# A change to a kernel

A Trainium2 kernel in Tile for eight cores. Each change is traced through the code before it is run; then its result is given, and at the end why.

## The inputs

From the reference program:

~~~python
D_MODEL = 1024
BATCH = 1
SEQ = 512
DEPTH = 2
GRID_W = 64
NA_HEADS = 8
NA_HEAD_DIM = 64
NA_WIN_ROWS = 8
NA_WIN_COLS = 16
NA_WIDTH = NA_HEADS * NA_HEAD_DIM
MLA_HEADS = 8
MLA_Q_RANK = 384
MLA_KV_RANK = 256
MLA_NOPE_DIM = 64
MLA_ROPE_DIM = 32
MLA_V_DIM = 64
MLA_WIDTH = MLA_HEADS * MLA_V_DIM
ROPE_BASE = 10000.0
Q_BLOCK = 128
N_EXPERTS = 16
EC_CAPACITY = 2
EXPERT_FF = 1024
PLE_DIM = 256
RMS_EPS = 1e-6
IN_SPLITS = [NA_WIDTH, NA_WIDTH, NA_WIDTH, MLA_Q_RANK, MLA_KV_RANK, MLA_ROPE_DIM, D_MODEL, D_MODEL]
IN_COLS = sum(IN_SPLITS)
IN_CUTS = [int(c) for c in np.cumsum(IN_SPLITS)[:-1]]
kernel_name = "hybrid_na_mla_ec_moe_encoder"
_drawn_inputs = setup_float32
def setup_float32(seed: int = 0) -> dict:
    key = jax.random.key(0)
    ks = jax.random.split(key, 24)
    def nrm(k, shape, scale):
        return jax.random.normal(k, shape, jnp.float32) * scale
    def gain(k, shape):
        return 1.0 + 0.01 * jax.random.normal(k, shape, jnp.float32)
    L, D = DEPTH, D_MODEL
    return {
        "x": nrm(ks[0], (BATCH, SEQ, D), 1.0),
        "p": nrm(ks[1], (DEPTH, BATCH, SEQ, PLE_DIM), 1.0),
        "norm_mix": gain(ks[2], (L, D)),
        "w_in": nrm(ks[3], (L, D, IN_COLS), D ** -0.5),
        "na_rpb": nrm(ks[4], (L, NA_HEADS, 2 * NA_WIN_ROWS - 1, 2 * NA_WIN_COLS - 1), 0.02),
        "mla_q_norm": gain(ks[5], (L, MLA_Q_RANK)),
        "mla_wq_up": nrm(ks[6], (L, MLA_Q_RANK, MLA_HEADS * (MLA_NOPE_DIM + MLA_ROPE_DIM)), MLA_Q_RANK ** -0.5),
        "mla_kv_norm": gain(ks[7], (L, MLA_KV_RANK)),
        "mla_wkv_up": nrm(ks[8], (L, MLA_KV_RANK, MLA_HEADS * (MLA_NOPE_DIM + MLA_V_DIM)), MLA_KV_RANK ** -0.5),
        "w_na_o": nrm(ks[9], (L, NA_WIDTH, D), NA_WIDTH ** -0.5),
        "w_mla_o": nrm(ks[10], (L, MLA_WIDTH, D), MLA_WIDTH ** -0.5),
        "w_out": nrm(ks[11], (L, D, D), D ** -0.5),
        "norm_moe": gain(ks[12], (L, D)),
        "w_router": nrm(ks[13], (L, D, N_EXPERTS), D ** -0.5),
        "moe_w1": nrm(ks[14], (L, N_EXPERTS, D, EXPERT_FF), D ** -0.5),
        "moe_w3": nrm(ks[15], (L, N_EXPERTS, D, EXPERT_FF), D ** -0.5),
        "moe_w2": nrm(ks[16], (L, N_EXPERTS, EXPERT_FF, D), EXPERT_FF ** -0.5),
        "norm_ple": gain(ks[17], (L, D)),
        "ple_gate_w": nrm(ks[18], (L, D, D), D ** -0.5),
        "ple_w": nrm(ks[19], (L, PLE_DIM, D), PLE_DIM ** -0.5),
        "norm_final": gain(ks[20], (D,)),
    }
def setup_float32(seed=0):
    import zlib
    import numpy as np
    out = dict(_drawn_inputs(seed))
    spreads = {}
    factors = {'norm_mix': 8.0,
     'na_rpb': 8.0,
     'mla_q_norm': 8.0,
     'mla_kv_norm': 8.0,
     'norm_moe': 4.176,
     'norm_ple': 185.445,
     'norm_final': 200.0}
    for name, (base, spread) in spreads.items():
        noise = np.random.default_rng([zlib.crc32(name.encode()), seed]).standard_normal(out[name].shape)
        drawn = base * np.exp(spread * noise) if base else spread * noise
        out[name] = __import__('jax').numpy.asarray(drawn.astype(out[name].dtype))
    for name, factor in factors.items():
        out[name] = (out[name] * factor).astype(out[name].dtype)
    return out
def setup_inputs():
    return {k: jnp.asarray(v).astype(jnp.bfloat16) for k, v in setup_float32(0).items()}
~~~

## The kernel

This version passes the check below. Parts that the changes do not touch are left out, as marked.

~~~python
import numpy as np
import ml_dtypes
import concourse.bass as bass
from concourse import mybir
BF = mybir.dt.bfloat16
F16 = mybir.dt.float16
F32 = mybir.dt.float32
A = mybir.AluOpType
AF = mybir.ActivationFunctionType
AX = mybir.AxisListType
CORES = ("core_a", "core_b", "hbm")
GROUP = [list(range(8))]
NEG = -30000.0
EPS = 1e-6
NT2 = 18
NW = 8
PIECES = ((0, 4), (4, 2), (6, 2))
E = mybir.EngineType
def input_shard_spec():
    return {
        "x": (None, CORES, None),
        "p": (None, None, CORES, None),
        "na_rpb": (None, CORES, None, None),
        "moe_w1": (None, CORES, None, None),
        "moe_w3": (None, CORES, None, None),
        "moe_w2": (None, CORES, None, None),
    }
def _win_start(c):
    return int(np.clip(c - 8, 0, 48))
BLK_START = [0, 8, 24, 32]
KIND_OF_BLK = [0, 1, 1, 2]
KIND_DELTA = [0, -8, -16]
def _tables():
# ... lines 34 to 40 left out
    mask = np.zeros((128, 3, 8, 32), np.float32)
    for kind, j in ((0, 0), (1, 1), (2, 3)):
        for qc in range(16):
            col = 16 * j + qc
            s = _win_start(col)
            for kc in range(32):
                kcol = BLK_START[j] + kc
                if not (s <= kcol < s + 16):
                    for qr in range(8):
                        mask[qr * 16 + qc, kind, :, kc] = NEG
    t["mask"] = mask.reshape(128, 768).astype(ml_dtypes.bfloat16)
    e = np.zeros((120, 2, 8, 8, 16), np.float32)
    for dr in range(15):
        for i in range(8):
            for ch in range(2):
                qc = 15 - (ch * 8 + i)
                for kr in range(8):
                    qr = kr + 7 - dr
                    if 0 <= qr < 8:
                        e[dr * 8 + i, ch, kr, qr, qc] = 1.0
    t["onehot"] = e.reshape(120, 2048).astype(ml_dtypes.bfloat16)
    freqs = 1.0 / (10000.0 ** (np.arange(0, 16, 2, dtype=np.float32) / np.float32(16)))
    rope = np.zeros((8, 32, 2, 64), np.float32)
    for row in range(8):
        for d in range(32):
            half, dd = d // 16, d % 16
            f = np.float32(freqs[dd % 8])
            pos = np.full(64, row, np.float32) if half == 0 else np.arange(64, dtype=np.float32)
            ang = (pos * f).astype(np.float32)
            rope[row, d, 0] = np.cos(ang)
            rope[row, d, 1] = np.sin(ang) * (-1.0 if dd < 8 else 1.0)
    t["rope"] = np.tile(rope, (1, 4, 1, 1))
    return t
def kernel(tc, ins, outs):
    nc = tc.nc
    tabs = _tables()
    dram = {k: nc.inline_tensor(v, name="tab_" + k) for k, v in tabs.items()}
    pid = nc.sync.partition_id()
    rpb_pad = nc.dram_tensor("rpb_pad", [2, 15, 64], BF, kind="Internal")
    out = outs[0]
    with tc.sbuf_pool(name="const", bufs=1) as cp, tc.sbuf_pool(name="wts", bufs=1) as wp, \
            tc.sbuf_pool(name="work", bufs=1) as sp, tc.psum_pool(name="ps", bufs=8) as pp, \
            tc.manual_schedule(engines={E.PE, E.Activation, E.DVE, E.Pool, E.SP}):
        def psum():
            return pp.tile([128, 512], F32, name="bank", tag="bank", bufs=7)
        def psum1():
            return pp.tile([128, 512], F32, name="gbank", tag="gbank", bufs=1)
        def t2(name, shape=(128, 8, 64), dt=F32):
            return sp.tile(list(shape), dt, name=name, tag="t2", bufs=NT2)
        ident = cp.tile([128, 128], F32, name="ident")
        identb = cp.tile([128, 128], BF, name="identb")
        identh = cp.tile([128, 128], F16, name="identh")
        misc = cp.tile([128, 128], F32, name="misc")
        thr = cp.tile([128, 15, 64], BF, name="thr")
        rope = cp.tile([128, 2, 64], F32, name="rope")
        ones = cp.tile([128, 128], F32, name="ones")
        bones = cp.tile([128, 128], F32, name="bones")
        id2 = cp.tile([128, 64], BF, name="id2")
# ... lines 99 to 102 left out
        g32 = cp.tile([128, 66], F32, name="g32")
        eps2 = cp.tile([64, 2], F32, name="eps2")
        mhalf = cp.tile([64, 2], F32, name="mhalf")
        wrout = cp.tile([128, 2, 8, 16], BF, name="wrout")
        rpbs = cp.tile([15, 2, 64], BF, name="rpbs")
        bias_t = [cp.tile([128, 3, 256], BF, name=f"bias{i}") for i in range(2)]
        gatew = cp.tile([1, 8], F32, name="gatew")
        nc.sync.dma_start(out=x_tok[:], in_=ins["x"][0, :, :])
        nc.scalar.dma_start(out=identb[:], in_=dram["identb"][:, :])
        nc.sync.dma_start(out=grow0[0:16, :], in_=ins["norm_mix"].rearrange("l (k p) -> (l k) p", p=128))
        nc.scalar.dma_start(out=grow0[16:22, :], in_=ins["mla_q_norm"].rearrange("l (k p) -> (l k) p", p=128))
        nc.scalar.dma_start(out=grow0[22:26, :], in_=ins["mla_kv_norm"].rearrange("l (k p) -> (l k) p", p=128))
        nc.sync.dma_start(out=ident[:], in_=dram["ident"][:, :])
        nc.vector.memset(ones[:], 1.0)
        nc.scalar.activation(gatew[0:1, 4:8], ones[0:1, 0:4], AF.Exp)
        gate_ins = [None]
        def gated(d):
            if gate_ins[0] is not None:
                tc.add_manual_dep(d.ins, gate_ins[0], mybir.DependencyInfo(mybir.DependencyClass.Sync, mybir.DependencyReason.DATA), reason="pace")
        def wchunk(name, src, tag="w", bufs=NW, shape=(128, 8, 512)):
            t = wp.tile(list(shape), BF, name=name, tag=tag, bufs=bufs)
            gated(nc.sync.dma_start(out=t[:], in_=src))
            return t
        W = [{}, {}]
        def kp(ap):
            return ap.rearrange("(k p) c -> p k c", p=128)
        def load_lat(l):
            w = W[l]
            win = kp(ins["w_in"][l])
            w["lat"] = wp.tile([128, 8, 704], BF, name=f"wlat{l}", tag="wlat", bufs=1)
            gated(nc.sync.dma_start(out=w["lat"][:, :, 0:672], in_=win[:, :, 1536:2208]))
        def load_up(l):
            w = W[l]
            up = wp.tile([128, 4352], BF, name=f"wup{l}", tag="wup", bufs=1)
            w["qup"] = up[:, 0:2304].rearrange("p (k c) -> p k c", k=3)
            w["kvup"] = up[:, 2304:4352].rearrange("p (k c) -> p k c", k=2)
            gated(nc.sync.dma_start(out=w["qup"], in_=kp(ins["mla_wq_up"][l])))
        def load_kvup(l):
            gated(nc.sync.dma_start(out=W[l]["kvup"], in_=kp(ins["mla_wkv_up"][l])))
        def load_nq(l):
            win = kp(ins["w_in"][l])
            W[l]["h"] = wp.tile([128, 8, 512], BF, name=f"wh{l}", tag="wh", bufs=1)
            for i, o in enumerate((0, 1024, 512)):
                gated(nc.sync.dma_start(out=W[l]["h"][:, :, 64 * i:64 * i + 64], in_=win[:, :, bass.ds(pid * 64 + o, 64)]))
        def load_g(l):
            win = kp(ins["w_in"][l])
            for i in range(2):
                gated(nc.sync.dma_start(out=W[l]["h"][:, :, 192 + 128 * i:320 + 128 * i], in_=win[:, :, bass.ds(pid * 128 + 2208 + 1024 * i, 128)]))
        def load_o(l):
            W[l]["oa"] = wchunk(f"woa{l}", kp(ins["w_na_o"][l]), shape=(128, 4, 1024))
            W[l]["ob"] = wchunk(f"wob{l}", kp(ins["w_mla_o"][l]), shape=(128, 4, 1024))
        def load_out(l, i):
            W[l].setdefault("out", []).append(wchunk(f"wout{l}_{i}", kp(ins["w_out"][l])[:, :, 512 * i:512 * i + 512]))
        def load_moe(l, e, names):
            d = W[l].setdefault(f"moe{e}", {})
            for n in names:
                src = kp(ins["moe_" + n][l, e])
                d[n] = [wchunk(f"{n}_{l}_{e}_{i}", src[:, :, 512 * i:512 * i + 512]) for i in range(2)]
        def load_w3(l, e, i):
            src = kp(ins["moe_w3"][l, e])
            W[l][f"moe{e}"].setdefault("w3", []).append(wchunk(f"w3_{l}_{e}_{i}", src[:, :, 512 * i:512 * i + 512]))
        def load_w2(l):
            W[l]["pw"] = []
            for k in range(2):
                t = t2(f"pw{l}_{k}", (128, 1024), BF)
                gated(nc.sync.dma_start(out=t[:], in_=ins["ple_w"][l, 128 * k:128 * k + 128, :]))
                W[l]["pw"].append(t)
            for e, i in ((0, 0), (1, 0), (0, 1), (1, 1)):
                src = kp(ins["moe_w2"][l, e])
                tag, bufs = {(0, 0): ("wlat", 1), (1, 0): ("wup", 1), (0, 1): ("wh", 1)}.get((e, i), ("w", NW))
                W[l][f"moe{e}"].setdefault("w2", []).append(wchunk(f"w2_{l}_{e}_{i}", src[:, :, 512 * i:512 * i + 512], tag=tag, bufs=bufs))
        def load_ple(l):
            src = kp(ins["ple_gate_w"][l])
            W[l]["pg"] = [wchunk(f"pg{l}_{i}", src[:, :, 512 * i:512 * i + 512]) for i in range(2)]
        nc.vector.memset(rpbs[:], 0.0)
        load_lat(0)
        load_nq(0)
        load_up(0)
        nc.sync.dma_start(out=rope[:], in_=dram["rope"][bass.ds(pid, 1), :, :, :].rearrange("o d t c -> (o d) t c"))
        nc.sync.dma_start(out=rpbs[:, :, 16:47], in_=ins["na_rpb"][:, 0, :, :].rearrange("l a b -> a l b"))
        nc.sync.dma_start(out=rpb_pad[:, :, :].rearrange("l a b -> a l b"), in_=rpbs[:])
        gts = []
        mask = t2("mask", (128, 3, 256), BF)
        onehot = [t2(f"onehot{i}", (120, 8, 128), BF) for i in range(2)]
        def load_consts():
            for ch in range(2):
                gated(nc.sync.dma_start(out=onehot[ch][:], in_=dram["onehot"][:, 1024 * ch:1024 * ch + 1024].rearrange("p (b c) -> p b c", b=8)))
            for l in range(2):
                gt = sp.tile([120, 2, 48], BF, name="gt", tag="gt", bufs=2)
                for ch in range(2):
                    src = bass.AP(rpb_pad[:, :, :].tensor, l * 960 + ch * 8, [[64, 15], [1, 8], [1, 48]])
                    gated(nc.sync.dma_start(out=gt[:, ch, :], in_=src))
                gts.append(gt)
                if l == 0:
                    gated(nc.sync.dma_start(out=mask[:], in_=dram["mask"][:, :].rearrange("p (a b) -> p a b", a=3)))
        def load_misc():
            for l in range(2):
                gated(nc.sync.dma_start(out=p_tok[:, l, :], in_=ins["p"][l, 0, :, :]))
            gated(nc.sync.dma_start(out=misc[:], in_=dram["misc"][:, :]))
            for l in range(2):
                gated(nc.sync.dma_start(out=wrout[:, l], in_=ins["w_router"][l].rearrange("(k p) e -> p k e", p=128)))
            gated(nc.sync.dma_start(out=grow[0:16, :], in_=ins["norm_moe"].rearrange("l (k p) -> (l k) p", p=128)))
            gated(nc.sync.dma_start(out=grow[16:32, :], in_=ins["norm_ple"].rearrange("l (k p) -> (l k) p", p=128)))
            gated(nc.sync.dma_start(out=grow[32:40, :], in_=ins["norm_final"].rearrange("(k p) -> k p", p=128)))
        nc.vector.memset(mhalf[:], -0.5)
        nc.vector.memset(eps2[:, 0:1], 384.0 * EPS)
        nc.vector.memset(eps2[:, 1:2], 256.0 * EPS)
        nc.vector.memset(bones[:], 0.0)
# ... lines 211 to 216 left out
        warmsrc = cp.tile([128, 512], BF, name="warmsrc")
        nc.gpsimd.memset(warmsrc[:], 0.0)
        def warm(n):
            ps = psum()
            for _ in range(n):
                nc.tensor.matmul(ps[:], identb[:], warmsrc[:], start=True, stop=True)
        def split(src, shape, name, lo=True, scale=None):
            hi = sp.tile(shape, F16, name=name + "_hi", tag=name + "_hi")
            if scale is None:
                nc.scalar.copy(hi[:], src)
            else:
                nc.scalar.mul(hi[:], src, scale)
            if not lo:
                return [hi]
            lw = sp.tile(shape, F16, name=name + "_lo", tag=name + "_lo")
            if scale is None:
                nc.vector.tensor_sub(lw[:], src, hi[:])
            else:
                nc.vector.scalar_tensor_tensor(out=lw[:], in0=src, scalar=scale, in1=hi[:], op0=A.mult, op1=A.subtract)
            return [hi, lw]
        def col_rstd(reds, eps, name, between=None, after=None):
            n = len(reds)
            ps = psum()
            for i, r in enumerate(reds):
                for j, rk_ in enumerate(r):
                    nc.tensor.matmul(ps[0:64, i:i + 1], rk_, ones[:, 0:1], start=(j == 0), stop=(j == len(r) - 1))
            sm = sp.tile([64, n], F32, name="sm" + name, tag=f"sm{n}", bufs=2)
            if n == 1:
                nc.vector.tensor_scalar(out=sm[:], in0=ps[0:64, 0:1], scalar1=eps, scalar2=None, op0=A.add)
            else:
                nc.vector.tensor_tensor(out=sm[:], in0=ps[0:64, 0:n], in1=eps, op=A.add)
            rsd = sp.tile([64, n], F32, name="rsd" + name, tag=f"rsd{n}", bufs=2)
            nc.gpsimd.tensor_tensor(out=rsd[:], in0=sm[:], in1=mhalf[:, 0:n], op=A.pow)
            if between is not None:
                between()
            else:
                warm(2)
            for i in range(n):
                nc.tensor.matmul(ps[:, 64 + 64 * i:128 + 64 * i], rsd[:, i:i + 1].to_broadcast([64, 128]), ident[0:64, 0:64], start=True, stop=True)
            if after is not None:
                after()
            elif between is None:
                warm(2)
            return ps[:, 64:64 + 64 * n]
        HV = (slice(0, 4), slice(4, 8))
        def rms_apply(xt, gain, lo=True, f32=False, after=None, parts=None):
            sq, xg, h = t2("sq"), t2("xg"), t2("h")
            for v in parts or HV:
                nc.scalar.activation(sq[:, v], xt[:, v], AF.Square)
            nc.gpsimd.tensor_tensor(out=xg[:], in0=xt[:], in1=gain.unsqueeze(2).to_broadcast([128, 8, 64]), op=A.mult)
            rs = col_rstd([[sq[:, k, :] for k in range(8)]], 1024.0 * EPS, "n", after=after)
            for v in HV:
                nc.vector.tensor_tensor(out=h[:, v], in0=xg[:, v], in1=rs.unsqueeze(1).to_broadcast([128, 4, 64]), op=A.mult)
            if f32:
                return h
            hi = sp.tile([128, 8, 64], F16, name="h_hi", tag="h_hi")
            for v in HV:
                nc.scalar.copy(hi[:, v], h[:, v])
            if not lo:
                return [hi]
            lw = sp.tile([128, 8, 64], F16, name="h_lo", tag="h_lo")
            for v in HV:
                nc.vector.tensor_sub(lw[:, v], h[:, v], hi[:, v])
            return [hi, lw]
        def accum(ps, pairs):
            n = len(pairs)
            for i, (lt, rt) in enumerate(pairs):
                nc.tensor.matmul(ps, lt, rt, start=(i == 0), stop=(i == n - 1))
        def mark():
            gate_ins[0] = nc.gpsimd.memset(gatew[0:1, 0:1], 0.0).ins.name
        def coll(outs):
            cm = tc.collective(replica_groups=GROUP, shared_outs=outs, sems=len(outs))
            return cm, cm.__enter__()
        def close(cm):
            cm.__exit__(None, None, None)
        xt = sp.tile([128, 8, 64], F32, name="xt0", tag="xt", bufs=2)
        psx = pp.tile([128, 8, 64], BF, name="psx", tag="bank", bufs=7)
# ... lines 294 to 296 left out
        psg = pp.tile([128, 26], BF, name="psg", tag="bank", bufs=7)
        nc.tensor.transpose(psg[:], grow0[:], identb[0:26, 0:26])
        for a, b, sc in ((0, 16, 32.0), (16, 22, float(np.sqrt(384.0))), (22, 26, 16.0)):
            nc.vector.tensor_scalar(out=g32[:, a:b], in0=psg[:, a:b], scalar1=sc, scalar2=None, op0=A.mult)
        def gain(i, l):
            o = (0, 26, 42, 58)[i] + 8 * l
            return g32[:, o:o + 8]
        def prep_kr(l):
            lat = W[l]["lat"]
            krv = lat[:, :, 640:704].rearrange("p k (r g s d) -> p k r g s d", r=2, g=2, s=2)
            for s in range(2):
                nc.gpsimd.tensor_copy(krv[:, :, 1, :, s, :], krv[:, :, 0, :, 1 - s, :])
        def prep_qr(l):
            w = W[l]
            w["qr"] = sp.tile([128, 3, 8, 32], BF, name=f"wqr{l}", tag="wqr")
            qv = w["qup"].rearrange("p k (h c) -> p k h c", h=8)
            for s in range(2):
                for g in range(2):
                    o = 64 + 16 * g + 8 * (1 - s)
                    nc.gpsimd.tensor_copy(w["qr"][:, :, :, 16 * g + 8 * s:16 * g + 8 * s + 8], qv[:, :, :, o:o + 8])
        pT = cp.tile([128, 2, 2, 64], BF, name="pT")
        def bias_mm():
            pss = []
            for kind in range(3):
                ps = psum()
                o = 16 + KIND_DELTA[kind]
                for kr in range(8):
                    accum(ps[:, kr * 32:kr * 32 + 32], [(onehot[ch][:, kr, :], gts[len(bias_ps)][:, ch, o:o + 32]) for ch in range(2)])
                pss.append(ps)
            bias_ps.append(pss)
        def bias_add(l):
            for kind in range(3):
                nc.vector.tensor_add(bias_t[l][:, kind, :], bias_ps[l][kind][:, 0:256], mask[:, kind, :])
        bias_ps = []
        def late_setup():
            psg = pp.tile([128, 40], BF, name="psg", tag="bank", bufs=7)
            nc.tensor.transpose(psg[:], grow[:], identb[0:40, 0:40])
            nc.vector.tensor_scalar(out=g32[:, 26:66], in0=psg[:], scalar1=32.0, scalar2=None, op0=A.mult)
            psp = pp.tile([128, 2, 2, 64], BF, name="psp", tag="bank", bufs=7)
            for l in range(2):
                for k in range(2):
                    nc.tensor.transpose(psp[:, l, k, :], p_tok[:, l, k * 128:(k + 1) * 128], identb[0:64, 0:64])
            nc.vector.tensor_copy(pT[:], psp[:])
            nc.vector.tensor_scalar(out=thr[:, 7, :], in0=misc[:, 64:128], scalar1=-1.2e-38, scalar2=None, op0=A.mult)
        v8 = lambda ap: ap.rearrange("p (h t) -> p h t", h=8)
        for l in range(2):
            w = W[l]
            two = l == 0
            nh = 2 if two else 1
            hall = [sp.tile([128, 8, 8, 64], F16, name=f"hall{q}", tag="e8", bufs=4) for q in range(2)]
            PD = F32 if two else F16
            idp = ident if two else identh
            recv = [t2(f"recv{f}", (128, 8, 64), PD) for f in range(2)]
            cm, cc = coll([hall[0][:], hall[1][:], recv[0][:], recv[1][:]])
# ... lines 351 to 354 left out
            if l == 0:
# ... lines 356 to 358 left out
                prep_kr(0)
            else:
                load_o(1)
                load_out(1, 0)
            def proj(ps, wt, c0, c1):
                accum(ps, [(wt[:, k, c0:c1], t[:, k, :]) for t in hs for k in range(8)])
            send = [t2(f"send{f}", (128, 8, 64), PD) for f in range(2)]
            ps_lat = psum()
# ... lines 367 to 373 left out
            def qv(q):
                for k in range(8):
                    nc.tensor.matmul(ps_qv[:], w["h"][:, k, 0:128], hall[q][:, :, k, :], start=(q == 0 and k == 0), stop=(q == 1 and k == 7))
            lx = t2("lx", (128, 5, 64))
            kt = sp.tile([128, 2, 64], F32, name="kt", tag="kt")
            C, Sn = rope[:, 0:1, :], rope[:, 1:2, :]
            def mid():
                for a, b, o in ((0, 3, 16 + 3 * l), (3, 5, 22 + 2 * l)):
                    nc.vector.tensor_tensor(out=lx[:, a:b], in0=ps_lat[:, a * 64:b * 64].rearrange("p (a b) -> p a b", a=b - a),
                                            in1=g32[:, o:o + b - a].unsqueeze(2).to_broadcast([128, b - a, 64]), op=A.mult)
                for b, (o, cs_) in enumerate(((64, C), (96, Sn))):
                    nc.vector.tensor_tensor(out=kt[64:96, b], in0=ps_kr[o:o + 32, 0:64], in1=cs_[o:o + 32, 0, :], op=A.mult)
                if l == 0:
                    prep_qr(0)
                warm(4)
            lrs = col_rstd([[lsq[:, k, :] for k in range(3)], [lsq[:, k, :] for k in range(3, 5)]], eps2[:], "l", between=mid)
            cc.wait_inc(cc.sems[0], 16, acquire=[hall[0][:]])
# ... lines 391 to 398 left out
            for g in range(2):
                accum(ps_qr[:, g * 64:g * 64 + 64], [(w["qr"][:, k, 4 * g:4 * g + 4, :].rearrange("p a b -> p (a b)"), t[:, k, :]) for t in ls for k in range(3)])
            for hh in range(8):
                accum(ps_mq[0:96, hh * 64:hh * 64 + 64], [(w["qup"][:, k, hh * 96:hh * 96 + 96], t[:, k, :]) for t in ls for k in range(3)])
            for hh in range(8):
                accum(ps_kv[:, hh * 64:hh * 64 + 64], [(w["kvup"][:, k, hh * 128:hh * 128 + 128], t[:, 3 + k, :]) for t in ls for k in range(2)])
            rt = [t2(f"rt{i}") for i in range(2)]
            for j in range(4):
# ... lines 407 to 417 left out
            if l == 0:
# ... lines 419 to 422 left out
                load_moe(0, 0, ("w1",))
            else:
                load_out(1, 1)
                load_moe(1, 0, ("w1",))
# ... lines 427 to 437 left out
            for j in range(4):
                cpy = nc.scalar.copy if j % 2 else nc.vector.tensor_copy
                cpy(vb[j // 2][64:128, j % 2], ps_qv[64:128, :].rearrange("p (r c) -> p r c", r=8)[:, :, BLK_START[j]:BLK_START[j] + 32])
            nc.scalar.copy(kl[:], ps_k[64:128, :])
# ... lines 442 to 445 left out
            tsend = sp.tile([128, 8, 2, 64], F32, name="tsend", tag="e4", bufs=3)
            trecv = sp.tile([128, 2, 8, 64], F32, name="trecv", tag="e4", bufs=3)
            ps_gate = {}
            def gate_mm(steps):
                for st in steps:
                    g, q, k = st // (8 * nh), (st // 8) % nh, st % 8
                    if st % (8 * nh) == 0:
                        ps_gate[g] = psum1()
                    nc.tensor.matmul(ps_gate[g][:], w["h"][:, k, 192 + 128 * g:320 + 128 * g], hall[q][:, :, k, :], start=(st % (8 * nh) == 0), stop=(st % (8 * nh) == 8 * nh - 1))
                    if st % (8 * nh) == 8 * nh - 1:
                        nc.scalar.activation(tsend[:, :, g, :], v8(ps_gate[g][:]), AF.Tanh, scale=0.5)
            S_ps, P_t, R_d, PT_t = {}, {}, {}, {}
            def att_S(i):
                ps = psum()
                S_ps[i] = ps
                if i < 4:
                    nc.tensor.matmul(ps[:, 0:256], qn[:, i].rearrange("p a b -> p (a b)"), kn[:, :, BLK_START[i]:BLK_START[i] + 32], start=True, stop=False)
                    nc.tensor.matmul(ps[:, 0:256], identb[:], bias_t[l][:, KIND_OF_BLK[i], :], start=False, stop=True)
                else:
                    nc.tensor.matmul(ps[:], qm[:, i - 4].rearrange("p a b -> p (a b)"), recv[1][0:96].rearrange("p r c -> p (r c)"), start=True, stop=True)
                n = 256 if i < 4 else 512
                nm = sp.tile([128, 1], F32, name="nm", tag="nm", bufs=6)
                nc.vector.tensor_reduce(out=nm[:], in_=ps[:, 0:n], op=A.max, axis=AX.X, negate=True)
                pt = t2("P", (128, 512), PD)
                den = sp.tile([128, 1], F32, name="den", tag="den", bufs=6)
                nc.scalar.activation(pt[:, 0:n], ps[:, 0:n], AF.Exp, bias=nm[:], scale=1.0, accum_out=den[:])
                rd = sp.tile([128, 1], F32, name="rd", tag="rd", bufs=6)
                P_t[i], R_d[i] = pt, (rd, den)
            def att_T(i):
                n = 256 if i < 4 else 512
                ps_t = pp.tile([128, 512], PD, name="ps_t", tag="bank", bufs=7)
                for c in range(n // 128):
                    nc.tensor.transpose(ps_t[:, c * 128:c * 128 + 128], P_t[i][:, c * 128:c * 128 + 128], idp[:])
                ptt = [t2("PT", (128, 512), F16) for _ in range(nh)]
                nc.vector.reciprocal(R_d[i][0][:], R_d[i][1][:])
                if two:
                    nc.scalar.copy(ptt[0][:, 0:n], ps_t[:, 0:n])
                    nc.vector.tensor_tensor(out=ptt[1][:, 0:n], in0=ps_t[:, 0:n], in1=ptt[0][:, 0:n], op=A.subtract)
                elif i in (0, 2, 6):
                    nc.scalar.copy(ptt[0][:, 0:n], ps_t[:, 0:n])
                else:
                    nc.vector.tensor_copy(ptt[0][:, 0:n], ps_t[:, 0:n])
                PT_t[i] = ptt
            def att_PV(i):
                ps_ov = psum()
                vs, o, n = (vn, 2 * i, 2) if i < 4 else (vm, 0, 4)
                accum(ps_ov[:, 0:64], [(PT_t[i][a][:, c * 128:c * 128 + 128], vs[b][:, o + c, :])
                                       for a, b in ((0, 0), (0, 1), (1, 0)) if max(a, b) < nh for c in range(n)])
                dst = osa[:, i] if i < 4 else osbm[:, i - 4]
                nc.vector.tensor_scalar(out=dst, in0=ps_ov[:, 0:64].unsqueeze(1).to_broadcast([128, 2, 64]), scalar1=R_d[i][0][:], scalar2=None, op0=A.mult)
            s2, osp = {}, {}
            def att_out(n, src):
                ps_ot = psum()
                for j in range(4):
                    nc.tensor.transpose(ps_ot[:, j * 128:j * 128 + 128], src[:, j].rearrange("p a b -> p (a b)"), ident[:])
                s2[n] = t2("send2" + n)
                nc.vector.tensor_copy(s2[n][:].rearrange("p r (j c) -> p r j c", j=4), ps_ot[:].rearrange("p (j r c) -> p r j c", j=4, r=8))
                cc.remote_dma_broadcast_einops(r2[n][:], s2[n][:], remote_sem=cc.sems["ab".index(n)], rearrange="R p S c -> S p R c")
            def o_split(n):
                hi = sp.tile([128, 4, 64], F16, name=f"o{n}_hi", tag=f"o{n}_hi")
# ... lines 506 to 509 left out
                if two:
                    lo = sp.tile([128, 4, 64], F16, name=f"o{n}_lo", tag=f"o{n}_lo")
                    for b in range(2):
                        q_ = slice(64 * b, 64 * b + 64)
                        nc.vector.tensor_sub(lo[q_], rv[q_, :, b, :], hi[q_])
                    res.append(lo)
                return res
            gpos = [0]
            def gates(n):
                gate_mm(range(gpos[0], gpos[0] + n))
                gpos[0] += n
            gates(3 if two else 4)
            if l == 0:
                bias_mm()
                bias_add(0)
                gates(2)
# ... lines 526 to 532 left out
            def v_copy(vs, ps):
                hi = vs[0][:].rearrange("p a b -> p (a b)")
                if two:
                    nc.scalar.copy(hi, ps[:])
                    nc.vector.tensor_tensor(out=vs[1][:].rearrange("p a b -> p (a b)"), in0=ps[:], in1=hi, op=A.subtract)
                else:
                    nc.vector.tensor_copy(hi, ps[:])
            for i in range(4):
                att_S(i)
                gates(2 if two else 1)
                if i == 1:
                    ps_vn = pp.tile([128, 512], PD, name="ps_vn", tag="bank", bufs=7)
                    for j in range(8):
                        nc.tensor.transpose(ps_vn[:, j * 64:j * 64 + 64], vb[j // 4][64:128, (j // 2) % 2, 4 * (j % 2):4 * (j % 2) + 4, :].rearrange("p a b -> p (a b)"), idp[64:128, 64:128])
                    v_copy(vn, ps_vn)
                if i == 2:
                    ps_vm = pp.tile([128, 256], PD, name="ps_vm", tag="bank", bufs=7)
                    for j in range(4):
                        for f in range(2):
                            nc.tensor.transpose(ps_vm[:, j * 64 + 32 * f:j * 64 + 32 * f + 32], recv[f][96:128, 2 * j:2 * j + 2, :].rearrange("p r c -> p (r c)"), idp[96:128, 96:128])
                    v_copy(vm, ps_vm)
            gsteps = (3, 4, 4, 3, 2, 2, 1, 0) if two else (2, 1, 1, 1, 1, 1, 1, 0)
            for i in range(8):
                att_T(i)
                if i + 4 < 8:
                    att_S(i + 4)
                gates(gsteps[i])
                if i:
                    att_PV(i - 1)
                if i == 5:
                    att_out("a", osa)
                if i == 6:
                    cc.remote_dma_broadcast_einops(trecv[:], tsend[:], remote_sem=cc.sems[2], rearrange="R p S g c -> S p g R c")
            att_PV(7)
            att_out("b", osbm)
            mark()
            for i, t in ((0, r2["a"]), (2, trecv), (1, r2["b"])):
                cc.wait_inc(cc.sems[i], 16, acquire=[t[:]])
            close(cm)
            rec_h = [sp.tile([128, 8, 512], F16, name=f"rec_h{q}", tag="e8", bufs=4) for q in range(nh)]
            rec_c = sp.tile([128, 8, 1], F32, name="rec_c", tag="rec_c")
            cm, cc = coll([rec_c[:]] + [t[:] for t in rec_h])
            if l == 0:
                load_moe(0, 0, ("w3",))
                load_moe(0, 1, ("w1",))
            else:
                load_w3(1, 0, 1)
                load_moe(1, 1, ("w1",))
                load_w3(1, 1, 0)
            osp["a"] = o_split("a")
            if l == 0:
                late_setup()
            def y_mm(n, ps, half):
                for m in range(4 * half, 4 * half + 4):
                    accum(ps[:, m * 64:m * 64 + 64], [(w["o" + n][:, k, m * 128:m * 128 + 128], t[:, k, :]) for t in osp[n] for k in range(4)])
            ps_y = psum()
            for half in range(2):
# ... lines 590 to 593 left out
            ms = [sp.tile([128, 512], F16, name=f"m_{q}", tag=f"m_{q}") for q in range(2 if two else 1)]
            ps_y = [psum(), psum()]
            for half in range(2):
# ... lines 597 to 600 left out
                nc.scalar.mul(ms[0][:, c], mg[:, c], 0.5)
                if two:
                    nc.vector.scalar_tensor_tensor(out=ms[1][:, c], in0=mg[:, c], scalar=0.5, in1=ms[0][:, c], op0=A.mult, op1=A.subtract)
            x1 = sp.tile([128, 8, 64], F32, name="x1", tag="xt", bufs=2)
            ps_x = [psum(), psum()]
            for kh in range(2):
                for m in range(8):
                    c0 = (m % 4) * 128
                    pr = [(t, k) for t in ms for k in range(4 * kh, 4 * kh + 4)]
                    for i, (t, k) in enumerate(pr):
                        nc.tensor.matmul(ps_x[m // 4][:, c0 // 2:c0 // 2 + 64], w["out"][m // 4][:, k, c0:c0 + 128], t[:, k * 64:k * 64 + 64],
                                         start=(kh == 0 and i == 0 and m % 4 == 0), stop=(kh == 1 and i == len(pr) - 1 and m % 4 == 3))
            for q_, v in enumerate(HV):
                nc.vector.tensor_tensor(out=x1[:, v], in0=xt[:, v], in1=ps_x[q_][:, 0:256].rearrange("p (k t) -> p k t", k=4), op=A.add)
            h2s = rms_apply(x1, gain(1, l), after=bias_mm if two else None)
            ps_r = psum()
            pr = [(t, k) for t in h2s for k in range(8)]
# ... lines 618 to 620 left out
            rm = sp.tile([128, 1], F32, name="rm", tag="rm")
            nc.vector.tensor_reduce(out=rm[:], in_=ps_r[:, 0:16], op=A.max, axis=AX.X, negate=True)
            re = sp.tile([128, 16], F32, name="re", tag="re")
            rsum = sp.tile([128, 1], F32, name="rsum", tag="rsum")
            nc.scalar.activation(re[:], ps_r[:, 0:16], AF.Exp, bias=rm[:], scale=1.0, accum_out=rsum[:])
            rr = sp.tile([128, 1], F32, name="rr", tag="rr")
# ... lines 627 to 629 left out
            for q in range(nh):
                ps = psum()
                for k in range(4):
                    for b in (0, 64):
                        nc.tensor.matmul(ps[b:b + 64, k * 128:k * 128 + 128], h2s[q][:, k + b // 16, :], identh[:], start=True, stop=True)
                ps_h.append(ps)
            nc.scalar.copy(send_h[:, 0, :], ps_h[0][:])
            ac = sp.tile([128, 8, 1], F32, name="ac", tag="ac")
            nc.vector.tensor_scalar(out=ac[0:64, :, 0], in0=re[0:64, 0:16:2], scalar1=rr[0:64], scalar2=None, op0=A.mult)
            nc.vector.tensor_scalar(out=ac[64:128, :, 0], in0=re[64:128, 1:16:2], scalar1=rr[64:128], scalar2=None, op0=A.mult)
            if two:
                nc.vector.tensor_copy(send_h[:, 1, :], ps_h[1][:])
            cc.remote_dma_broadcast_einops(rec_c[:], ac[:], remote_sem=cc.sems[0], rearrange="R p S c -> S p R c")
            for q in range(nh):
                cc.remote_dma_broadcast_einops(rec_h[q][:], send_h[:, q, :], remote_sem=cc.sems[1 + q], repeat="R p f -> S p R f")
            mark()
            cc.wait_inc(cc.sems[0], 16, acquire=[rec_c[:]])
            cm1, cc1 = cm, cc
            if l == 0:
                load_w3(0, 1, 0)
                load_w3(0, 1, 1)
                load_w2(0)
                load_ple(0)
            else:
                load_w3(1, 1, 1)
                load_w2(1)
                load_ple(1)
            rs_ = [sp.tile([128, 8 * nh * 4 * 64], F16, name=f"rs{i}", tag="e8", bufs=4) for i in range(4)]
            def pieces(a, b):
                vs = [a[:].rearrange("p (r h m c) -> p r h m c", r=8, h=nh, m=4)]
                for i in range(2):
                    vs.append(b[:, i * 1024 * nh:(i + 1) * 1024 * nh].rearrange("p (r h m c) -> p r h m c", r=8, h=nh, m=2))
                return vs
            colv = rec_c[:, :, 0]
            dg = [t2(f"dg{q}", (128, 4, 64)) for q in range(2)]
            ps_b = psum()
            warm(4)
            for q in range(2):
                v = slice(4 * q, 4 * q + 4)
                nc.vector.tensor_tensor(out=dg[q][:], in0=id2[:].unsqueeze(1).to_broadcast([128, 4, 64]), in1=colv[:, v].unsqueeze(2).to_broadcast([128, 4, 64]), op=A.mult)
            if two:
                bias_add(1)
            for q in range(2):
                nc.tensor.matmul(ps_b[:, 256 * q:256 * q + 256], bones[:], dg[q][:].rearrange("p a b -> p (a b)"), start=True, stop=True)
            warm(5)
            rowb = ps_b[:].rearrange("p (a b) -> p a b", a=8)
            rank = sp.tile([128, 8], F32, name="rank", tag="rank")
            junk = sp.tile([128, 8, 64], BF, name="junk", tag="junk")
            disp = t2("disp", (128, 8, 2, 64), F16)
            ps_g = [psum(), psum()]
            rk = sp.tile([128, 4, 2, 2], F32, name="rk", tag="rk")
            def disp_e(g, e, eng):
                for r in range(2):
                    eng.tensor_scalar(out=disp[:, 2 * g + r, e, :], in0=misc[:, 0:64], scalar1=rk[:, g, e, r:r + 1], scalar2=None, op0=A.is_equal)
            def gather(g):
                for r in (2 * g, 2 * g + 1):
                    for q in range(nh):
                        for k in range(4):
                            for b in (0, 64):
                                nc.tensor.matmul(ps_g[b // 64][:, k * 128:k * 128 + 128], rec_h[q][b:b + 64, r, k * 128:k * 128 + 128],
                                                 disp[b:b + 64, r].rearrange("p a b -> p (a b)"), start=(r == 0 and q == 0 and k == 0), stop=(r == 5 and q == nh - 1 and k == 3))
            def count(r):
                nc.vector.scalar_tensor_tensor(out=junk[:], in0=rowb, scalar=rec_c[:, r, :], in1=thr[:, 7 - r:15 - r, :],
                                               op0=A.subtract, op1=A.is_gt, accum_out=rank[:, r:r + 1])
# ... lines 694 to 700 left out
            def count_own(r):
                nc.vector.scalar_tensor_tensor(out=jb[r][:, r, :], in0=rowb[:, r, :], scalar=rec_c[:, r, :], in1=thr[:, 7, :], op0=A.subtract, op1=A.is_gt)
            def count_sum(r):
                nc.scalar.activation(junk2[:], jb[r][:], AF.Copy, accum_out=rank[:, r:r + 1])
            def sel(g):
                ps_rk = psum()
                for e in range(2):
                    for b in (0, 64):
                        nc.tensor.matmul(ps_rk[b:b + 64, 2 * e:2 * e + 2], ident[:, 64 * e:64 * e + 64], rank[:, 2 * g:2 * g + 2], start=True, stop=True)
                nc.scalar.copy(rk[:, g].rearrange("p a b -> p (a b)"), ps_rk[:, 0:4])
# ... lines 711 to 718 left out
            sel(0)
            warm(2)
            count_own(7)
            count_own(6)
# ... lines 723 to 730 left out
            sel(1)
            warm(3)
            count(4)
            for e in range(2):
# ... lines 735 to 751 left out
            ps_c = pp.tile([128, 8, 64], F16, name="ps_c", tag="bank", bufs=7)
            for r in range(8):
                nc.tensor.transpose(ps_c[:, r, :], disp[0:64, r].rearrange("p a b -> p (a b)"), identh[0:64, 0:64])
            comb = sp.tile([128, 512], F16, name="comb", tag="comb")
            nc.scalar.copy(comb[:], ps_c[:].rearrange("p a b -> p (a b)"))
            val = sp.tile([128, 1], F32, name="val", tag="val")
# ... lines 758 to 760 left out
            for e in range(2):
# ... lines 762 to 764 left out
                for n in ("w1", "w3"):
                    for m in range(8):
                        ps = pb["w1"] if n == "w1" else ps3[m // 4]
                        c0 = (m % 4) * 128
                        accum(ps[:, m * 64:m * 64 + 64], [(w[f"moe{e}"][n][m // 4][:, k, c0:c0 + 128], t[:, k, 64 * e:64 * e + 64]) for t in xs for k in range(8)])
                th = t2("th", (128, 512))
                gg = t2("gg", (128, 512))
                gq = [sp.tile([128, 512], F16, name=f"g{e}_{q}", tag=(("h_hi", "h_lo"), ("m_0", "m_1"))[e][q]) for q in range(nh)]
# ... lines 773 to 776 left out
                for half in range(2):
# ... lines 778 to 780 left out
                    if nh > 1:
                        nc.vector.scalar_tensor_tensor(out=gq[1][:, c], in0=gg[:, c], scalar=0.5, in1=gq[0][:, c], op0=A.mult, op1=A.subtract)
                gs.append(gq)
            ps_z = [psum(), psum()]
            zsteps = [(k, q) for q in range(nh) for k in range(8)]
            def z_mm(n, i0, i1):
                for i in range(i0, i1):
                    k, q = zsteps[i]
                    for e in range(2):
                        nc.tensor.matmul(ps_z[n][64 * e:64 * e + 64, :], gs[e][q][:, k * 64:k * 64 + 64], w[f"moe{e}"]["w2"][n][:, k, :],
                                         start=(i == 0), stop=(i == len(zsteps) - 1))
            ys = [t2(f"ys{q}", (128, 1024), F16) for q in range(nh)]
            x2 = sp.tile([128, 8, 64], F32, name="x2", tag="xt", bufs=2)
            def z_out(n):
                c = slice(512 * n, 512 * n + 512)
                nc.scalar.activation(ys[0][:, c], ps_z[n][:], AF.Copy, scale=val[:])
                if nh > 1:
                    nc.vector.scalar_tensor_tensor(out=ys[1][:, c], in0=ps_z[n][:], scalar=val[:], in1=ys[0][:, c], op0=A.mult, op1=A.subtract)
            def combine(i):
                m0, nm_ = PIECES[i]
                pss = [psum() for _ in range(nm_)]
                for q in range(nh):
                    for m in range(nm_):
                        c = (m0 + m) * 128
                        nc.tensor.matmul(pss[m][:], ys[q][:, c:c + 128], comb[:], start=(q == 0), stop=(q == nh - 1))
                for m in range(nm_):
                    pv = pss[m][:].rearrange("p (r c) -> p r c", r=8)
                    if two:
                        nc.scalar.copy(s4[i][:, :, 0, m, :], pv)
                        nc.vector.tensor_tensor(out=s4[i][:, :, 1, m, :], in0=pv, in1=s4[i][:, :, 0, m, :], op=A.subtract)
                    elif m % 2:
                        nc.scalar.copy(s4[i][:, :, 0, m, :], pv)
                    else:
                        nc.vector.tensor_copy(s4[i][:, :, 0, m, :], pv)
                cc.remote_dma_broadcast_einops(r4[i], s4[i], remote_sem=cc.sems[i], rearrange="R p S h m c -> S p R h m c")
            nz = len(zsteps)
            z_mm(0, 0, nz)
            z_out(0)
# ... lines 819 to 821 left out
            z_out(1)
            for i in range(1, len(PIECES)):
                combine(i)
            mark()
            for i in range(len(PIECES)):
                cc.wait_inc(cc.sems[i], 16, acquire=[r4[i]])
            close(cm)
# ... lines 829 to 835 left out
            for m in range(8):
                accum(ps_pw[:, m * 64:m * 64 + 64], [(w["pw"][k][:, m * 128:m * 128 + 128], pT[:, l, k, :]) for k in range(2)])
            for i, (m0, nm_) in enumerate(PIECES):
                ps = psum()
                accum(ps[:, 0:64 * nm_], [(identh[:], r4[i][:, r, q].rearrange("p m c -> p (m c)")) for r in range(8) for q in range(nh)])
                nc.vector.tensor_tensor(out=x2[:, m0:m0 + nm_], in0=x1[:, m0:m0 + nm_], in1=ps[:, 0:64 * nm_].rearrange("p (m c) -> p m c", m=nm_), op=A.add)
            h3s = rms_apply(x2, gain(2, l), lo=two, parts=[slice(m0, m0 + n) for m0, n in PIECES])
            if l == 0:
                prep_kr(1)
                prep_qr(1)
            tp = t2("tp", (128, 512))
            x3 = sp.tile([128, 8, 64], F32, name="x3", tag="xt", bufs=2)
            for half in range(2):
                c = slice(256 * half, 256 * half + 256)
                ps_pg = psum()
                for m in range(4):
                    accum(ps_pg[:, m * 64:m * 64 + 64], [(w["pg"][half][:, k, m * 128:m * 128 + 128], t[:, k, :]) for t in h3s for k in range(8)])
                nc.scalar.activation(tp[:, c], ps_pg[:, 0:256], AF.Tanh, scale=0.5)
                nc.vector.scalar_tensor_tensor(out=tp[:, c], in0=tp[:, c], scalar=1.0, in1=ps_pw[:, c], op0=A.add, op1=A.mult)
                nc.vector.scalar_tensor_tensor(out=x3[:, HV[half]].rearrange("p a b -> p (a b)"), in0=tp[:, c], scalar=0.5, in1=x2[:, HV[half]].rearrange("p a b -> p (a b)"), op0=A.mult, op1=A.add)
            xt = x3
        every = [sp.tile([64, 8, 512], BF, name=f"every{n}", tag="e8", bufs=4) for n in range(2)]
# ... lines 858 to 860 left out
        ps = psum()
# ... lines 862 to 870 left out
        sm = sp.tile([64, 1], F32, name="smf", tag="sm1", bufs=2)
        nc.vector.tensor_scalar(out=sm[:], in0=ps[0:64, 0:1], scalar1=1024.0 * EPS, scalar2=None, op0=A.add)
        rsd = sp.tile([64, 1], F32, name="rsdf", tag="rsd1", bufs=2)
# ... lines 874 to 889 left out
~~~

## The check

Each version is built for the chip and then run in the instruction-level simulator with its race detector on. The run must end, and the outputs must be finite and agree with the reference within bounds. A version can fail by a data race, a semaphore race, a deadlock, NaN or inf, wrong values, a read of memory that it has not written, or a refusal by the build. The simulator fills memory that was never written with NaN and refuses most reads of bytes that still belong to an earlier tile. Tile gives a tile its slot at its first write; tiles of one tag take their slots in the order in which the code first writes them, while other ready work may be reordered; a deadlock over slots is found when the kernel is built. The race detector takes semaphore waits and drains, with what follows from them, as order. Queue order serves between TensorE's matmuls and transposes, except in the row-tile case below; on another engine it does not order a compute instruction's write after an earlier compute instruction's read, whatever the distance. It also counts as data races, when nothing orders them, two engines on one PSUM bank and 32-partition quadrant, reads included; two matmuls from different row tiles of one tiling mode into one bank and quadrant; and two Pool instructions in which different Q7 cores both read or both write the same 16 partitions, the cores being counted from each operand's start partition. A wait on an engine's compute instruction covers its earlier compute instructions. Most reads of SBUF or PSUM bytes last written under another tensor's name are refused, padding included.

## Change 1, to the kernel above

~~~diff
--- before.py
+++ after.py
@@ -183,10 +183,11 @@
         nc.sync.dma_start(out=rpb_pad[:, :, :].rearrange("l a b -> a l b"), in_=rpbs[:])
         gts = []
         mask = t2("mask", (128, 3, 256), BF)
-        onehot = [t2(f"onehot{i}", (120, 8, 128), BF) for i in range(2)]
+        onehot_t = sp.tile([120, 2, 8, 128], BF, name="onehot", tag="e4", bufs=3)
+        onehot = [onehot_t[:, i] for i in range(2)]
         def load_consts():
             for ch in range(2):
-                gated(nc.sync.dma_start(out=onehot[ch][:], in_=dram["onehot"][:, 1024 * ch:1024 * ch + 1024].rearrange("p (b c) -> p b c", b=8)))
+                gated(nc.sync.dma_start(out=onehot[ch], in_=dram["onehot"][:, 1024 * ch:1024 * ch + 1024].rearrange("p (b c) -> p b c", b=8)))
             for l in range(2):
                 gt = sp.tile([120, 2, 48], BF, name="gt", tag="gt", bufs=2)
                 for ch in range(2):
@@ -249,12 +250,15 @@
             nc.gpsimd.tensor_tensor(out=rsd[:], in0=sm[:], in1=mhalf[:, 0:n], op=A.pow)
             if between is not None:
                 between()
+            elif after is not None:
+                after((0,))
+                warm(1)
             else:
                 warm(2)
             for i in range(n):
                 nc.tensor.matmul(ps[:, 64 + 64 * i:128 + 64 * i], rsd[:, i:i + 1].to_broadcast([64, 128]), ident[0:64, 0:64], start=True, stop=True)
             if after is not None:
-                after()
+                after((1,))
             elif between is None:
                 warm(2)
             return ps[:, 64:64 + 64 * n]
@@ -315,15 +319,15 @@
                     o = 64 + 16 * g + 8 * (1 - s)
                     nc.gpsimd.tensor_copy(w["qr"][:, :, :, 16 * g + 8 * s:16 * g + 8 * s + 8], qv[:, :, :, o:o + 8])
         pT = cp.tile([128, 2, 2, 64], BF, name="pT")
-        def bias_mm():
-            pss = []
-            for kind in range(3):
+        def bias_mm(kinds=(0, 1, 2)):
+            if kinds[0] == 0:
+                bias_ps.append([])
+            for kind in kinds:
                 ps = psum()
                 o = 16 + KIND_DELTA[kind]
                 for kr in range(8):
-                    accum(ps[:, kr * 32:kr * 32 + 32], [(onehot[ch][:, kr, :], gts[len(bias_ps)][:, ch, o:o + 32]) for ch in range(2)])
-                pss.append(ps)
-            bias_ps.append(pss)
+                    accum(ps[:, kr * 32:kr * 32 + 32], [(onehot[ch][:, kr, :], gts[len(bias_ps) - 1][:, ch, o:o + 32]) for ch in range(2)])
+                bias_ps[-1].append(ps)
         def bias_add(l):
             for kind in range(3):
                 nc.vector.tensor_add(bias_t[l][:, kind, :], bias_ps[l][kind][:, 0:256], mask[:, kind, :])
@@ -552,17 +556,21 @@
                             nc.tensor.transpose(ps_vm[:, j * 64 + 32 * f:j * 64 + 32 * f + 32], recv[f][96:128, 2 * j:2 * j + 2, :].rearrange("p r c -> p (r c)"), idp[96:128, 96:128])
                     v_copy(vm, ps_vm)
             gsteps = (3, 4, 4, 3, 2, 2, 1, 0) if two else (2, 1, 1, 1, 1, 1, 1, 0)
-            for i in range(8):
-                att_T(i)
+            def att_loop(i):
                 if i + 4 < 8:
                     att_S(i + 4)
                 gates(gsteps[i])
                 if i:
                     att_PV(i - 1)
-                if i == 5:
+                if i == 4:
                     att_out("a", osa)
                 if i == 6:
                     cc.remote_dma_broadcast_einops(trecv[:], tsend[:], remote_sem=cc.sems[2], rearrange="R p S g c -> S p g R c")
+            att_T(0)
+            for i in range(8):
+                if i + 1 < 8:
+                    att_T(i + 1)
+                att_loop(i)
             att_PV(7)
             att_out("b", osbm)
             mark()
@@ -663,7 +671,9 @@
             colv = rec_c[:, :, 0]
             dg = [t2(f"dg{q}", (128, 4, 64)) for q in range(2)]
             ps_b = psum()
-            warm(4)
+            if two:
+                bias_mm((2,))
+            warm(3 if two else 4)
             for q in range(2):
                 v = slice(4 * q, 4 * q + 4)
                 nc.vector.tensor_tensor(out=dg[q][:], in0=id2[:].unsqueeze(1).to_broadcast([128, 4, 64]), in1=colv[:, v].unsqueeze(2).to_broadcast([128, 4, 64]), op=A.mult)
~~~

### Trace

1. The diff, hunk by hunk.
   - Hunk A: `onehot` moves from two `t2` tiles to one `[120, 2, 8, 128]` BF tile in tag `e4` (3 slots). The DMA target becomes `onehot[ch]`, a slice.
   - Hunk B: `col_rstd` calls `after((0,))` and `warm(1)` before the broadcast matmuls, then `after((1,))` behind them. It touches tag `bank`.
   - Hunk C: `bias_mm(kinds)` appends to `bias_ps` in parts and indexes `gts[len(bias_ps) - 1]`.
   - Hunk D: the attention loop runs `att_T` one trip ahead, and `att_out("a", osa)` moves from i == 5 to i == 4. It touches `t2`, `bank`, `gbank`, `rd`, `den`, `nm` and `sems[0]`, among others.
   - Hunk E: `bias_mm((2,))` when `two`, and `warm(3)` in place of `warm(4)`.

2. Bytes of the new tile: 2*8*128*2 = 4096 per partition. `tsend` is 8*2*64*4 = 4096, and `trecv` is the same. The slot size of `e4` does not grow, and there is no new tag. `t2` keeps its 18 slots, so the space is unchanged.

3. Operands. `onehot_t[:, i]` is an access of shape [120, 8, 128], and `onehot[ch][:, kr, :]` is [120, 128] bf16 with unit step. `gts[...][:, ch, o:o+32]` has 120 partitions, so K = 120 on both sides. The DMA source `dram["onehot"][:, 1024*ch:...]` rearranged with b=8 is [120, 8, 128], matching the target. Both halves are written in `load_consts`, under the name that the matmuls read, and partitions 120 to 127 are never read.

4. Can the `e4` slots close a cycle? Among the printed tiles the first writes are: onehot, then tsend and trecv of layer 0, then those of layer 1. Onehot's last reader is `bias_mm((2,))` in layer 0. Layer 0 fills exactly three slots. Layer 1's pair is first written after layer 0's collective on `tsend`/`trecv` has been closed and after `bias_mm((2,))`. All three slots are then releasable by earlier work. Another `e4` user in the left-out lines (99 to 102, 442 to 445, 735 to 751, for example) could change this. None is visible, so this stays a residual risk.

5. `bias_mm` by hand.
   - Layer 0, first call: kinds = (0, 1, 2), `bias_ps` goes to length 1, `gts[0]` is used, three banks are stored. This matches the old index 0.
   - `after((0,))`: kinds[0] == 0, the length becomes 2, and `gts[1]` is used.
   - `after((1,))`: no append, still `gts[1]`, entry 1.
   - `bias_mm((2,))`: entry 2.
   - `bias_add(1)` reads `bias_ps[1][0..2]`, and in the code it comes after all three.

   Is `after` ever given elsewhere? `rms_apply(x1, gain(1, l), after=bias_mm if two else None)` is the only printed use, so the append happens once. In layer 1 `after` is None and the old branch runs. The "l" call has `between=mid` and takes the first branch, as before.

6. Accumulation in these banks. Each `kr` opens with start, closes with stop on its 32 columns, and is complete before the next start. The PSUM page of the Trainium skill says that a start clears written-bits over the bank and quadrants but leaves the data, so the finished columns survive. Kind 0 and the warm matmul go into their own banks, not into the `ps` of `col_rstd`. The broadcast matmul into `ps[:, 64:128]` still waits for `rsd`, hence for the DVE read of `ps[0:64, 0:1]`. No bank is shared by PE and DVE at once.

7. Bank slots around the bias (7). First writes: kind 0, the warm bank, kind 1, `ps_r`, two `ps_h`, kind 2, the warm bank, `ps_b` (written only at its matmul), leaving aside banks in unprinted lines. Under strict rotation the second warm bank, seven after kind 0, needs `bias_add(1)` kind 0. That DVE instruction follows only the `dg` products, which need `rec_c` and `id2`, and kind 0's own matmuls. It needs neither that warm bank nor `ps_b`. With any free slot allowed, kinds 0 to 2, `ps_b` and up to two `ps_h` make six beside the warm bank. Kind 2's add needs kind 2's matmuls, which stand before the warm ones. No loop forms.

8. Attention order, first trips: S(0) to S(3), T(0); i=0: T(1), S(4); i=1: T(2), S(5), PV(0). Middle, i=4: T(5), no S, PV(3), out a. Last, i=7: no T, PV(6), then PV(7). T(i+1) reads `P_t[i+1]`, made by S(i+1) at trip i-3 or before the loop. PV(i-1) reads `PT_t[i-1]`, made two trips back.

9. Does `att_out("a", osa)` at i == 4 read `osa` fully written? PV at trip i writes index i-1, so at i=4 PV(3) writes `osa[:, 3]`, the last of its four blocks, and the call stands after it. The order across DVE and PE is a data dependence, which Tile covers with a semaphore. The send signals `sems[0]` once as before, and `wait_inc(cc.sems[0], 16, ...)` stays single. Its target `r2["a"]` belongs to the same open collective.

10. Do the gate steps still finish before the send at i == 6? Layer 0: 3 + 2 + 4*2 = 13, then 3+4+4+3+2+2+1 = 19, which makes 32 = 2*8*2. Layer 1: 4 + 4 + 8 = 16 = 2*8. Both end at i=6 or earlier, ahead of the `tsend` broadcast in the same trip. The single `gbank` slot is recycled by the tanh, as its order is unchanged.

11. `t2` pressure, layer 0. Before, at S(i+4): P i+1 to i+4 is 4, PT i-1 and i is 4, total 8. Now, at T(i+1): P i+1 to i+3 is 3, PT i-1, i, i+1 is 6, total 9. That is one more, against two slots freed by onehot. At i=5, P 6 and 7 plus six PT plus `send2a` is 9. Layer 1: before 4+2 = 6, now 3+3 = 6, with onehot long gone in either version. No first write gains a wait on later PE work.

12. Small tags with 6 slots. `rd` is first written in T: i-1, i, i+1 live, three. `den` spans S to T: at most four at the start, three later. `nm` dies at the exp. `bank`: each S bank is freed by its max and exp, and each `ps_t` by its copy; none is held for a later instruction.

13. Engine order in a trip. PE: T(i+1), S(i+4), gates, PV(i-1). DVE: reciprocal(i+1) and its subtraction, max(i+4), scale(i-1). ACT: copy(i+1), exp(i+4), then the gates' Tanh in a trip where a gate group ends. The exp of P(i+1) was issued at least three trips or calls earlier. Every wait points at earlier work on the other queue. On `ps_t`, the DVE subtraction reads `ptt[0]`, so it follows the ACT copy; the reciprocal touches SBUF only.

14. Weighing. Names, indices, counts, banks and slots all close on the printed lines. The riskiest new access is onehot's stay in an `e4` slot until `bias_mm((2,))`, closed by `tag="e4", bufs=3` with only `tsend` and `trecv` beside it in layer 0. Should an unseen tile use that tag, the failure would be a slot deadlock. The forecast is a pass.

Verdict before the run: it passes the check (chance of passing: 83 in 100).

### Result

The version passed the check.

## Why change 1 passed

A near version deadlocked:

~~~text
concourse.bass_interp.DeadlockException: Deadlock detected!
Tile gbank_743 (needed by I-744, InstMatmult from kernel.py::457) is waiting for a slot of tag 'gbank' (without tag= or offset=, a tile's tag is its name) of pool 'ps' (bufs=1); all of that tag's slots are held by gbank_564.
Tile P_719 (needed by I-721, InstActivation from kernel.py::474) is waiting for a slot of tag 't2' of pool 'work' (bufs=18); all of that tag's slots are held by PT_702, PT_703, PT_710, PT_711, P_693, grow_121, mask_151, onehot0_152, onehot1_153, p_tok_120, qm_546, recv1_186, recv2a_560, recv2b_561, vm0_631, vm1_632, vn0_629, vn1_630.
[cut]
~~~

From that version to this one:

~~~diff
--- before.py
+++ after.py
@@ -184,8 +184,9 @@
         gts = []
         mask = t2("mask", (128, 3, 256), BF)
-        onehot = [t2(f"onehot{i}", (120, 8, 128), BF) for i in range(2)]
+        onehot_t = sp.tile([120, 2, 8, 128], BF, name="onehot", tag="e4", bufs=3)
+        onehot = [onehot_t[:, i] for i in range(2)]
         def load_consts():
             for ch in range(2):
-                gated(nc.sync.dma_start(out=onehot[ch][:], in_=dram["onehot"][:, 1024 * ch:1024 * ch + 1024].rearrange("p (b c) -> p b c", b=8)))
+                gated(nc.sync.dma_start(out=onehot[ch], in_=dram["onehot"][:, 1024 * ch:1024 * ch + 1024].rearrange("p (b c) -> p b c", b=8)))
             for l in range(2):
                 gt = sp.tile([120, 2, 48], BF, name="gt", tag="gt", bufs=2)
~~~

The weakest place is the 18-slot `t2` pool tag under the earlier `att_T(i + 1)`. The near run lists all 18 holders: 11 that outlive these trips (`grow`, `mask`, `p_tok`, `qm`, `recv1`, two `recv2`, four `vn`/`vm`), two `onehot`, four PT and one P.

Counted through the code, the numbers make `P_693` the tile of `att_S(3)`, `P_719` that of `att_S(4)`, and the PTs those of `att_T(0)` and `att_T(1)`. P2 is absent because the transposes of `att_T(2)`, on TensorE ahead of step 16, have released it. P3 goes only with `att_T(3)`, behind step 16. Its Exp waits for a slot. The Tanh that frees `gbank_564` stands behind that Exp on ScalarE. `gbank_743`, with `bufs=1`, waits for the Tanh; its matmul, step 16, stands before `att_PV(0)` on TensorE, and only that PV frees the first PTs. Cycle.

`onehot_t = sp.tile(..., tag="e4", bufs=3)` returns two slots: 11 + 4 PT + P3 + P4 = 17, or 18 until `att_T(2)` releases P2. The Exp runs, then the Tanh, the gate matmul and PV(0).

In the kernel before the change `onehot` also sat in `t2`, but there `att_T(1)` released P1, on TensorE ahead of step 16, and only two PTs were held. The deciding rule comes from the message and the check's slot rule, with the written order that `tc.manual_schedule` fixes on each of its engines: in such a region a slot wait must not depend on work written behind it on its engine.

On a chip. No chip run of this version is shown, and a pass in the simulator leaves that open.

The trace in hindsight. The forecast was right. Step 11 decided it, but only in part: its 9 includes P i+1, which the transposes release before the PTs are written, so 8 are live, and it never adds the 11 standing ones. 11 + 8 = 19 exceeds 18, so its "No first write gains a wait" was not shown by its sum.

Step 13 is false: "Every wait points at earlier work on the other queue". In trip 1, 17 slots are held, the first PT of `att_T(2)` takes the 18th, and the second waits for `att_PV(0)`, issued later. This is harmless, since the Tanh is already ahead. The same wait makes step 12's "none is held for a later instruction" false: the subtraction that needs the second PT still has to read the `ps_t` of `att_T(2)`, so that bank is held until `att_PV(0)` has run.

Step 10 counted the gates correctly but closed the `gbank` slot without following ScalarE's queue. Step 4 rested on left-out lines; the pass settles its `e4` doubt.

To carry over. When a software-pipelined loop holds more tiles of one tag, add the tag's standing holders to the loop's tiles, then follow each slot wait through the engine queues, including any single-slot PSUM tag between the waiter and the releasing matmul.
